# A change to a kernel

A Trainium2 kernel in raw Bass. Each change is traced through the code before it is run; then its result is given, and at the end why.

## The inputs

From the reference program:

~~~python
D_MODEL = 1024
BATCH = 1
SEQ = 256
DEPTH = 1
N_MEM = 256
SSD_EXPAND = 2
D_INNER = SSD_EXPAND * D_MODEL
SSD_HEAD_DIM = 64
SSD_HEADS = D_INNER // SSD_HEAD_DIM
SSD_GROUPS = 4
SSD_STATE = 128
CONV_WIDTH = 4
SSD_CHUNK = 128
XBC_DIM = D_INNER + 2 * SSD_GROUPS * SSD_STATE
MLA_HEADS = 16
QK_NOPE_DIM = 64
QK_ROPE_DIM = 32
QK_HEAD_DIM = QK_NOPE_DIM + QK_ROPE_DIM
V_HEAD_DIM = 64
Q_LORA_RANK = 384
KV_LORA_RANK = 256
ROPE_THETA = 10000.0
Q_BLOCK = 128
XA_HEADS = 4
XA_HEAD_DIM = D_MODEL // XA_HEADS
N_EXPERT_GROUPS = 4
EXPERTS_PER_GROUP = 8
N_EXPERTS = N_EXPERT_GROUPS * EXPERTS_PER_GROUP
TOP_K = 2
D_EXPERT = 256
RMS_EPS = 1e-6
IN_SPLITS = (D_INNER, XBC_DIM, SSD_HEADS, Q_LORA_RANK, KV_LORA_RANK, QK_ROPE_DIM, D_MODEL, D_MODEL)
IN_PROJ_DIM = D_INNER + XBC_DIM + SSD_HEADS + Q_LORA_RANK + KV_LORA_RANK + QK_ROPE_DIM + 2 * D_MODEL
PLE_DIM = 256
MIX_WIDTH = D_MODEL
HG_WIDTH = D_MODEL // 2
HG_HEADS = 4
HG_DK = HG_WIDTH // HG_HEADS
HG_CHUNK = 64
def setup_inputs(seed=0):
    out = dict(first_inputs(seed))
    for name, value in second_inputs(seed + 1).items():
        if name != "x":
            out[name + "_2"] = value
    return out
def setup_inputs(seed=0):
    import zlib
    import numpy as np
    out = dict(_drawn_inputs(seed))
    spreads = {}
    factors = {'ssd_norm': 3.183,
     'q_a_norm': 8.0,
     'kv_a_norm': 4.364,
     'norm_xattn': 5.792,
     'norm_mem': 3.575,
     'b_router_group': 22.523,
     'b_router_expert': 25.839,
     'hg_out_norm_2': 2.814,
     'norm_moe': 6.75,
     'sb_out_norm_2': 2.807}
    for name, (base, spread) in spreads.items():
        noise = np.random.default_rng([zlib.crc32(name.encode()), seed]).standard_normal(out[name].shape)
        drawn = base * np.exp(spread * noise) if base else spread * noise
        out[name] = jnp.asarray(drawn.astype(out[name].dtype))
    for name, factor in factors.items():
        out[name] = (out[name] * factor).astype(out[name].dtype)
    return out
~~~

## The kernel

This version passes the check below. Parts that the changes do not touch are left out, as marked.

~~~python
import numpy as np
import concourse.bass as bass
from concourse import mybir
F32 = mybir.dt.float32
F32R = mybir.dt.float32r
I32 = mybir.dt.int32
U8 = mybir.dt.uint8
ALU = mybir.AluOpType
ACT = mybir.ActivationFunctionType
AX = mybir.AxisListType
KB = 1024
NEG = -1.0e30
EPS = 1e-6
NRAW = 4
PIECE = 2048
# ... lines 16 to 24 left out
    def did(self, name, *label, by=1):
        self.count[name] = self.count.get(name, 0) + by
        if label:
            self.value[label] = name, self.count[name]
        return self.sem(name), by
# ... lines 30 to 39 left out
    def wait_ge(self, sem, n):
        if sem is None:
            assert isinstance(self.e, Idle), n
            return
        key = sem.name
        if self.done.get(key, 0) < n:
            self.done[key] = n
            self.e.wait_ge(sem, n)
# ... lines 48 to 67 left out
    def take(self, *use, among=(0, 1, 2, 3, 4, 5, 6, 7)):
        i = self.turn.get(among, 0)
        self.turn[among] = i + 1
        b = among[i % len(among)]
        n = self.uses.get(b, 0)
        self.uses[b] = n + 1
        self.of[use] = b
        self.marks.value["emptied", *use] = f"{self.name}{b}", n + 1
        return self.tiles[b], (self.marks.sem(f"{self.name}{b}"), n)
    def ps(self, *use):
        return self.tiles[self.of[use]]
    def emptied(self, *use):
        return self.marks.did(f"{self.name}{self.of[use]}")
# ... lines 81 to 169 left out
def build(nc, I, out, parts, vectors):
# ... lines 171 to 181 left out
    hi = [sb(f"whi{i}", [128, PIECE], F32R) for i in range(3)]
    lo = [sb(f"wlo{i}", [128, PIECE], F32R) for i in range(3)]
# ... lines 184 to 188 left out
    T8, T8b = sb("T8", [128, 8, 256], F32), sb("T8b", [128, 8, 256], F32)
    cst_at = at[0]
    cst, ones = sb("cst", [128, 896], F32), sb("ones", [128, 128], F32)
# ... lines 192 to 213 left out
    did, at_, now = marks.did, marks.at, marks.now
    bank, sbank, dbank, tbank, ebank = (Banks(marks, psum, n) for n in ("bank", "sbank", "dbank", "tbank", "ebank"))
# ... lines 216 to 225 left out
    first = {name: p[0] for name, p in place.items()}
    moe0, moe1 = first["e_gate"], first["hz"]
    expert = {(n, e): i for n in ("gate", "up", "down") for e, i in enumerate(place["e_" + n])}
    ffn = {(n, c): i for n in ("gate", "up", "down") for c, i in enumerate(place["f_" + n])}
# ... lines 230 to 326 left out
    sq, sk = R("sq", [128, 4, 256], F32, 16 * KB), R("sk", [128, 4, 256], F32, 20 * KB)
# ... lines 328 to 333 left out
    XP, r1 = R("XP", [128, 8, 256], F32, 0), R("r1", [128, 256], F32, 74 * KB)
# ... lines 335 to 337 left out
    Sps = [six(T8b), R("Sp1", [128, 4, 384], F32, 34 * KB)[:, :, :]]
    MIh, MIl = R("MIh", [128, 8, 256], F32R, 62 * KB), R("MIl", [128, 8, 256], F32R, 0)
    mx = R("mx", [128, 8, 256], F32, 48 * KB)
# ... lines 341 to 343 left out
    fah = [R(f"ffnah{j}", [128, 2, 256], F32R, (44 + 2 * j) * KB) for j in range(2)]
    fal = [R(f"ffnal{j}", [128, 2, 256], F32R, (48 + 2 * j) * KB) for j in range(2)]
    sqb, pp = R("sqb", [128, 8, 256], F32, 40 * KB), R("pp", [128, 8, 256], F32, 0)
    ff, pg = R("ff", [128, 8, 256], F32, 52 * KB), R("pg", [128, 8, 256], F32, 60 * KB)
    id4 = ident.unsqueeze(1).broadcast_to([128, 4, 128])
    nqk4 = n_qk.unsqueeze(1).broadcast_to([128, 4, 128])
    SC = 96.0 ** -0.5
    ru2 = ru[:, :].unsqueeze(1).broadcast_to([128, 2, 256])
    rh2 = rs[:, 256:512].unsqueeze(1).broadcast_to([128, 2, 256])
# ... lines 353 to 358 stand in the diff
            for k in range(kt):
                if ready is not None:
                    w.wait_ge(*ready(k))
                pe.matmul(ps, h(k), xh(k), start=start and k == 0, stop=False, skip_group_check=loose)
                pe.matmul(ps, h(k), xl(k), start=False, stop=False, skip_group_check=loose)
                t = pe.matmul(ps, l(k), xh(k), start=False, stop=stop and k == kt - 1, skip_group_check=loose)
            return t
        def chunk(name, c, xh, xl, kt, ready, nt=2, banks=bank, among=(0, 1, 2, 3, 4, 5, 6, 7), between=None):
            i = first[name] + c
            h, l = split_of(i)
            ps, free = banks.take(name, c, among=among)
            w.wait_ge(*free)
            w.wait_ge(*at_("split", i))
            for j in range(nt):
                if j and between is not None:
                    between()
                t = triple(ps[:, 256 * j:256 * j + 256], lambda k: h[:, k, 128 * j:128 * j + 128], lambda k: l[:, k, 128 * j:128 * j + 128],
                           lambda k: xh[:, k, :], lambda k: xl[:, k, :], kt, ready)
            t.then_inc(*did("w_used", "used", i))
        def chunks_late(name, cs, xh, xl, kt, ready, late):
            pss = {}
            for part in (range(late), range(late, kt)):
                for c in cs:
# ... lines 382 to 387 left out
                    for j in range(2):
                        d, f = pss[c][:, 256 * j:256 * j + 256], slice(128 * j, 128 * j + 128)
                        for k in part:
                            w.wait_ge(*ready(k))
# ... lines 392 to 396 left out
        def chunk_tok(name, c, xh, xl, kt, ready, banks=bank):
            i = first[name] + c
            h, l = split_of(i)
            ps, free = banks.take(name, c)
            w.wait_ge(*free)
            w.wait_ge(*at_("split", i))
            for j in range(2):
                t = triple(ps[:, 256 * j:256 * j + 256], lambda k: xh[:, k, 128 * j:128 * j + 128], lambda k: xl[:, k, 128 * j:128 * j + 128],
                           lambda k: h[:, k, :], lambda k: l[:, k, :], kt, ready)
            t.then_inc(*did("w_used", "used", i))
        def norm_sum(nm, nt, ng=1, banks=bank):
            ps, free = banks.take(nm, "ms")
            v = T8[:, 0:ng * nt, :].rearrange("p (g k) n -> p g k n", g=ng)
            m = nt if nt % 2 else 1
            w.wait_ge(*free)
            w.wait_ge(*at_(nm, "squares"))
# ... lines 413 to 421 stand in the diff
                w.wait_ge(*ready(k))
                for j in range(2):
                    t = pe.matmul(ps[:, 256 * j:256 * j + 256], wt[:, k, 128 * j:128 * j + 128], x[:, k, :],
                                  start=n == j == 0, stop=n == 7, skip_group_check=True)
            t.then_inc(*did("w_used", "used", i))
        def row_sum(nm, ps, acc):
            w.wait_ge(*at_(nm, "acc"))
            for h in range(2):
                t = pe.matmul(ps, ones[:, :], acc[:, h, :], start=h == 0, stop=h == 1)
            return t
        w.wait_ge(*at_("ones"))
        def u_ready(k):
            return at_("n_mix", "lo", k // 2)
        def slim(i, ps):
            wt = plain_of(i)
            w.wait_ge(*at_("loaded", i))
            for k in range(8):
                w.wait_ge(*at_("n_mix", "x", k))
                t = pe.matmul(ps, wt[:, k, :], XP[:, k, :], start=k == 0, stop=k == 7)
            t.then_inc(*did("w_used", "used", i))
        ps, free = bank.take("dt")
        slim(first["dt"], ps[:, 0:256])
        ps, free = bank.take("n_mix", "ms")
        row_sum("n_mix", ps[:, 0:256], T8).then_inc(*did("norm_pe", "n_mix", "ms"))
        for c in range(2):
            chunk_plain(first["lora"] + c, XP, lambda k: at_("n_mix", "x", k), "lora", c, banks=bank)
        ps, free = bank.take("ckv_kpe")
        w.wait_ge(*free)
        for j, name in enumerate(("ckv", "kpe")):
            slim(first[name], ps[:, 256 * j:256 * j + 256])
        ps, free = bank.take("dtk")
# ... lines 453 to 510 left out
        for _ in side:
# ... lines 512 to 522 left out
        for q in range(4):
# ... lines 524 to 528 left out
            w.wait_ge(*at_("n_qa", "lo", 0))
# ... lines 530 to 542 left out
        for q in range(2):
            i = first["kv_b"] + q
            h, l = split_of(i)
            w.wait_ge(*at_("n_ckv", "lo", 0))
# ... lines 547 to 685 left out
        lg_ps, free = bank.take("lg")
# ... lines 687 to 696 left out
        ps, free = bank.take("n_moe", "ms")
        w.wait_ge(*free)
        w.wait_ge(*at_("n_moe", "acc"))
# ... lines 700 to 702 left out
        t.then_inc(*did("norm_pe", "n_moe", "ms"))
# ... lines 704 to 711 left out
        ps, free = bank.take("count")
# ... lines 713 to 717 left out
        ps, free = bank.take("rank")
# ... lines 719 to 740 left out
        def pre2_sum():
# ... lines 742 to 744 left out
            row_sum("n_pre2", ps[:, 256:512], sqb).then_inc(*did("norm_pe", "n_pre2", "ms"))
# ... lines 746 to 748 left out
        ps, free = ebank.take("rcol")
# ... lines 750 to 753 left out
        t.then_inc(*did("norm_pe", "n_pre2", "turned"))
# ... lines 755 to 794 left out
        def stick_z(g):
            w.wait_ge(*at_("emptied", "sk", 1))
            w.wait_ge(*at_("emptied", "sq", 1))
            for hl in range(4):
# ... lines 799 to 803 left out
                pe.matmul(ps[:, 256:384], sk[o:o + 64, tl, 128:256], sq[o:o + 64, tl, 128:256]).then_inc(*did("sb_pe", "sz", hd))
# ... lines 805 to 827 left out
        def half_norm_sum(nm, k0):
            ps, free = ebank.take(nm, "ms")
            w.wait_ge(*free)
            w.wait_ge(*at_(nm, "squares"))
            for k in range(4):
                t = pe.matmul(ps[:, 0:256], ones[:, :], T8[:, k0 + k, :], start=k == 0, stop=k == 3)
            t.then_inc(*did("norm_pe", nm, "ms"))
        chunk("sk", 0, XUh, XUl, 8, None, banks=ebank)
        hgrn_diag()
        hgrn_scores(0)
        chunk("sk", 1, XUh, XUl, 8, None, banks=ebank)
        hgrn_scores(1)
        chunk_tok("hv", 0, XUh, XUl, 8, None, banks=ebank)
        hgrn_scores(2)
        stick_z(0)
        chunk_tok("hv", 1, XUh, XUl, 8, None, banks=ebank)
        hgrn_scores(3)
        stick_z(1)
        chunk_tok("sv", 0, XUh, XUl, 8, None, banks=ebank)
        hgrn_scores(4)
        stick_rem(0)
        chunk_tok("sv", 1, XUh, XUl, 8, None, banks=ebank)
# ... lines 850 to 852 left out
        chunk("hg", 0, XUh, XUl, 8, None, banks=ebank)
        hgrn_scores(7)
        stick_out(0)
        stick_out(1)
        hgrn_out()
        chunk("hg", 1, XUh, XUl, 8, None, banks=ebank, between=lambda: half_norm_sum("n_sb", 4))
        half_norm_sum("n_hg", 0)
        chunk_plain(first["w_out2"], T8b, lambda k: at_("mi", "x", k // 2), "w_out2", 0, ks=(4, 5, 6, 7, 0, 1, 2, 3))
        for c in range(1, 4):
# ... lines 862 to 868 stand in the diff
            h, l = split_of(i)
            ps, free = ebank.take("ffn", n, c, among=(0, 1, 2, 3))
            w.wait_ge(*free)
            w.wait_ge(*at_("split", i))
            for j in range(2):
                t = triple(ps[:, 256 * j:256 * j + 256], lambda k: h[:, k, 128 * j:128 * j + 128], lambda k: l[:, k, 128 * j:128 * j + 128],
                           lambda k: XUh[:, k, :], lambda k: XUl[:, k, :], 8, ready)
            t.then_inc(*did("w_used", "used", i))
        def ffn_down(c):
            i = ffn["down", c]
            h, l = split_of(i)
            for _, free in yb:
                w.wait_ge(*free)
            w.wait_ge(*at_("split", i))
            w.wait_ge(*at_("ffn", "lo", c))
            for d in range(8):
                ps = yb[d // 2][0][:, 256 * (d % 2):256 * (d % 2) + 256]
                t = triple(ps, lambda k: h[:, k, 128 * d:128 * d + 128], lambda k: l[:, k, 128 * d:128 * d + 128],
                           lambda k: fah[c % 2][:, k, :], lambda k: fal[c % 2][:, k, :], 2, start=c == 0 and d % 2 == 0, stop=c == 10, loose=True)
# ... lines 888 to 894 stand in the diff
        row_sum("n_ffn", ps[:, 0:256], T8).then_inc(*did("norm_pe", "n_ffn", "ms"))
        for c in range(11):
            if c < 10:
                ffn_up("gate", c + 1)
                ffn_up("up", c + 1)
            ffn_down(c)
        i = first["ple_proj"]
        h, l = split_of(i)
        w.wait_ge(*at_("split", i))
        w.wait_ge(*at_("pt", "lo"))
        def ple_proj(q):
            ps, free = ebank.take("ple_proj", q, among=(0, 1, 2, 3))
# ... lines 907 to 916 left out
        ps, free = ebank.take("n_post2", "ms", among=(4, 5, 6, 7))
        w.wait_ge(*free)
        row_sum("n_post2", ps[:, 0:256], T8).then_inc(*did("norm_pe", "n_post2", "ms"))
        ple_proj(2)
        ple_proj(3)
        chunk_plain(first["ple_gate"], H, lambda k: at_("post2", k // 2), "ple_gate", 0, among=(4, 5, 6, 7))
        for c in (1, 2):
            chunk("ple_gate", c, XUh, XUl, 8, split_ready("hx"), banks=ebank, among=(4, 5, 6, 7))
# ... lines 925 to 936 left out
    def pe_dense(pe, w):
        for use in routed:
            w.wait_ge(*at_("emptied", *use))
        ps, free = dbank.take("dcombT", among=(0, 1, 2, 3))
# ... lines 941 to 945 left out
        ps, free = dbank.take("rrow", among=(0, 1, 2, 3))
# ... lines 947 to 953 left out
        for _, free in yb:
# ... lines 955 to 987 left out
    def pe_sparse(pe, w):
        for use in routed:
            w.wait_ge(*at_("emptied", *use))
# ... lines 991 to 1082 left out
    def pe_last(pe, w):
        w.wait_ge(*at_("last", "act"))
        w.wait_ge(*at_("last", "shs"))
        ps, free = tbank.take("turn", among=(0,))
        for k in range(2):
            t = pe.transpose(ps[:, 128 * k:128 * k + 128], shs[:, 128 * k:128 * k + 128], ident)
        t.then_inc(*did("last_pe", "last", "turn"))
# ... lines 1090 to 1093 left out
        for f in range(2):
            for k in range(2):
                for e in range(4):
# ... lines 1097 to 1101 left out
                    elif k == 1 and e == 3:
                        t.then_inc(*did("last_pe", "last", "down"))
        w.wait_ge(*at_("last", "pt"))
        for d in range(8):
# ... lines 1106 to 1108 left out
            if d % 2:
                t.then_inc(*did("last_pe", "last", "y", d // 2))
    def act_program(act):
# ... lines 1112 to 1117 left out
        def copy(out, in_, **kw):
            return act.activation(out, in_, ACT.Copy, **kw)
        def ahead(last, stop):
            while state["split"] <= last and state["split"] < stop:
                i = state["split"]
                state["split"] += 1
                if i in unsplit:
                    continue
                w.wait_ge(*at_("loaded", i))
                for t in split_since[i]:
                    if t is not None:
                        w.wait_ge(*at_(*t))
                r, h = raw_of(i), hi[turn_of(i) % 3]
                n = pieces[i][1] * pieces[i][2]
                copy(h[:, 0:n], r).then_inc(*did("w_hi", "hi", i))
        def upcoming(name, c, stop=moe0):
            ahead(first[name] + c + 2, stop)
        def norm(nm, src, nt, D, gain, src_at, free_at, ng=1, hs=None, banks=bank):
# ... lines 1136 to 1140 left out
            act.activation(T8[:, 0:m, :], src[:, 0:m, :], ACT.Square).then_inc(*did("norm_act", nm, "sq" if n % 2 == 0 else "squares"))
# ... lines 1142 to 1147 left out
            ps, r = banks.ps(nm, "ms"), rs[:, 0:256 * ng]
            table(LOGEXP)
            w.wait_ge(*at_(nm, "ms"))
            act.activation(r, ps[:, 0:256 * ng], ACT.Ln, scale=1.0 / D, bias=epsc).then_inc(*banks.emptied(nm, "ms"))
            w.wait_ge(*at_("emptied", nm, "ms"))
            act.activation(r, r, ACT.Exp, scale=-0.5).then_inc(*did("norm_act", nm, "r"))
            yield
            if hs is not None:
                for i, (k0, k1) in enumerate(cuts):
                    w.wait_ge(*at_(nm, "dst", i))
                    copy(hs[:, k0:k1, :], T8b[:, k0:k1, :]).then_inc(*did("norm_act", nm, "hi", i))
# ... lines 1159 to 1161 left out
        def square(nm, dst, src, c):
            act.activation(dst[:, 2 * c:2 * c + 2, :], src, ACT.Square).then_inc(*did("norm_act", nm, "sq", c))
        def root(nm, r, banks, D=1024):
            table(LOGEXP)
            w.wait_ge(*at_(nm, "ms"))
            act.activation(r, banks.ps(nm, "ms")[:, 0:256], ACT.Ln, scale=1.0 / D, bias=epsc).then_inc(*banks.emptied(nm, "ms"))
# ... lines 1168 to 1176 left out
        def evac(dst, *use, func=ACT.Copy, banks=bank):
            w.wait_ge(*at_("used", first[use[0]] + use[1]))
            act.activation(dst, halves(banks.ps(*use)), func).then_inc(*banks.emptied(*use))
# ... lines 1180 to 1288 left out
        for q in range(4):
            upcoming("q_b", q)
            w.wait_ge(*at_("qn", q))
            if q == 0:
                w.wait_ge(*at_("n_ya8", "lo", 1))
            copy(qn[:, 2 * q:2 * q + 2, :], halves(bank.ps("qn", q))).then_inc(*bank.emptied("qn", q))
            w.wait_ge(*at_("used", first["q_b"] + q))
            copy(qp[:, q, :], bank.ps("qp", q)[:, 0:256]).then_inc(*bank.emptied("qp", q))
        for q in range(2):
            upcoming("kv_b", q)
            for r in range(2):
# ... lines 1300 to 1305 left out
                copy(kn[1][64:128, a:a + 2, :], ps[64:128, :, :]).then_inc(*bank.emptied("kn", q, r))
            for j in range(2):
                w.wait_ge(*(at_("v", q, 0) if j == 0 else at_("used", first["kv_b"] + q)))
                copy(V[:, j, 512 * q:512 * q + 512], bank.ps("v", q, j)[:, :]).then_inc(*bank.emptied("v", q, j))
# ... lines 1310 to 1318 left out
        def turned_p(g):
# ... lines 1320 to 1322 left out
            for j in range(2):
                copy(PT0[:, 2 * j:2 * j + 2, :], halves(bank.ps("pT", g, j))).then_inc(*bank.emptied("pT", g, j))
            copy(PT1[:, :, :], halves(bank.ps("pT", g, 2), 4)).then_inc(*bank.emptied("pT", g, 2))
        def values(g):
            w.wait_ge(*at_("o", g))
            copy(OAh[:, 2 * g:2 * g + 2, :], halves(bank.ps("o", g))).then_inc(*did("mla_act", "mla", "oh", g))
# ... lines 1329 to 1352 left out
        for c in range(4):
            upcoming("mla_out", c)
            w.wait_ge(*at_("mix", "sum", c))
            copy(MXh[:, 2 * c:2 * c + 2, :], G[:, 2 * c:2 * c + 2, :]).then_inc(*did("mix_act", "mix", "hi", c))
# ... lines 1357 to 1380 left out
        for c in range(4):
            upcoming("xv", c)
            w.wait_ge(*at_("used", first["xv"] + c))
            copy(v2[:, :, 256 * c:256 * c + 256], halves(bank.ps("xv", c))).then_inc(*bank.emptied("xv", c))
        for mj in range(2):
            for r in range(2):
                w.wait_ge(*at_("xa_pT", mj, r))
                copy(PXT[mj][:, 2 * r:2 * r + 2, :], halves(bank.ps("xpT", mj, r))).then_inc(*bank.emptied("xpT", mj, r))
        for hd in range(4):
            w.wait_ge(*at_("xa_o", hd))
            copy(OXh[:, 2 * hd:2 * hd + 2, :], halves(bank.ps("xo_h", hd))).then_inc(*did("xa_act", "xa", "oh", hd))
        for c in range(4):
            upcoming("xo", c)
            w.wait_ge(*at_("n_xattn", "lo", 1))
# ... lines 1395 to 1401 left out
        w.wait_ge(*at_("n_moe", "ms"))
        sums = bank.ps("n_moe", "ms")[:, 0:8].rearrange("p (j n) -> p j n", j=2)[:, :, 0]
        act.activation(rmoe, sums, ACT.Ln, scale=1.0 / 1024, bias=epsc).then_inc(*bank.emptied("n_moe", "ms"))
        w.wait_ge(*at_("emptied", "n_moe", "ms"))
        act.activation(rmoe, rmoe, ACT.Exp, scale=-0.5).then_inc(*did("norm_act", "n_moe", "r"))
        w.wait_ge(*at_("n_moe", "r"))
        for q in range(2):
            for j in range(2):
                w.wait_ge(*at_("xtok", j, q))
                copy(XT[:, j, 512 * q:512 * q + 512], bank.ps("xtok", j, q)[:, :], scale=rmoe[:, j:j + 1]).then_inc(*bank.emptied("xtok", j, q))
# ... lines 1412 to 1429 left out
        w.wait_ge(*at_("last", "turn"))
        copy(aT[:, :, :], halves(tbank.ps("turn")[:, 0:256])).then_inc(*tbank.emptied("turn"))
        w.wait_ge(*at_("last", "down"))
        copy(Y[:, 0:512], tbank.ps("down", 0)[:, :]).then_inc(*tbank.emptied("down", 0))
        state["table"], state["split"] = LOGEXP, moe1
        end = len(pieces)
# ... lines 1436 to 1444 left out
        for c in range(4):
            for k in (2 * c, 2 * c + 1):
                t = act.activation(sqb[:, k, :], H[:, k, :], ACT.Square, scale=gf[:, k:k + 1])
            t.then_inc(*did("norm_act", "n_pre2", "sq", c))
        ahead(first["hq"] + 1, end)
        w.wait_ge(*at_("n_pre2", "ms"))
        ps = ebank.ps("n_pre2", "ms")
# ... lines 1452 to 1501 left out
        def keys(c):
            evac(sk[:, 2 * c:2 * c + 2, :], "sk", c, banks=ebank)
# ... lines 1504 to 1520 left out
        soft_z(1)
        tokens("sv", sv, 0)
        level(6)
        ahead(first["hg"] + 1, end)
        stick_a(0)
        tokens("sv", sv, 1)
        level(7)
        stick_a(1)
# ... lines 1529 to 1534 stand in the diff
                w.wait_ge(*at_(x, q))
                act.activation(T8[:, k:k + 2, :], halves(ebank.ps(x, q)), ACT.Square).then_inc(*did("norm_act", nm, "squares"))
            for q in range(2):
                for r in range(2):
                    k = k0 + 2 * q + r
# ... lines 1540 to 1560 stand in the diff
            gained("n_ffn", H, col["ffn_pre_norm_2"], c)
            upper_x("n_ffn", c)
        for c in range(4):
            square("n_ffn", T8, H[:, 2 * c:2 * c + 2, :], c)
        ahead(ffn["gate", 0] + 2, end)
        root("n_ffn", ru[:, :], ebank)
        w.wait_ge(*at_("dma", "p"))
        copy(PTh[:, :, :], pT[:, :, :]).then_inc(*did("ffn_act", "pt", "hi"))
        def ffn_act(c):
            s = c % 2
            ahead(ffn["gate", c] + 2, end)
            ahead(ffn["up", c] + 2, end)
            table(SILU)
            w.wait_ge(*at_("emptied", "ffn", "gate", c))
            act.activation(fhs[s][:, :, :], fhs[s][:, :, :], ACT.Silu).then_inc(*did("ffn_act", "ffn", "silu", c))
            w.wait_ge(*at_("emptied", "ffn", "up", c))
            if c > 1:
                w.wait_ge(*at_("used", ffn["down", c - 2]))
            copy(fah[s][:, :, :], fhs[s][:, :, :]).then_inc(*did("ffn_act", "ffn", "hi", c))
        ffn_act(0)
        for c in range(11):
            if c < 10:
                ffn_act(c + 1)
            ahead(ffn["down", c] + 2, end)
        table(LOGEXP)
        ahead(first["ple_proj"], end)
        for c in range(4):
            w.wait_ge(*at_("emptied", "ff", c))
            square("n_post2", T8, ff[:, 2 * c:2 * c + 2, :], c)
        ahead(first["ple_gate"] + 1, end)
        root("n_post2", rs[:, 0:256], ebank)
        for q in range(4):
            w.wait_ge(*(at_("ple_proj", q) if q < 3 else at_("used", first["ple_proj"])))
            copy(pp[:, 2 * q:2 * q + 2, :], halves(ebank.ps("ple_proj", q))).then_inc(*ebank.emptied("ple_proj", q))
        for c in range(4):
            w.wait_ge(*at_("post2", c))
            copy(XUh[:, 2 * c:2 * c + 2, :], H[:, 2 * c:2 * c + 2, :]).then_inc(*did("hx_act", "hx", "hi", c))
# ... lines 1598 to 1604 left out
    def act_dense(act, w, table):
# ... lines 1606 to 1608 left out
        for e in range(32):
            if e > 3:
                w.wait_ge(*at_("used", expert["down", e - 4]))
            w.wait_ge(*at_("used", expert["gate", e]))
            t = act.activation(dhs[e % 4][:, :, :], halves(dbank.ps("dup", "gate", e)), ACT.Silu)
            t.then_inc(*dbank.emptied("dup", "gate", e))
        table(LOGEXP)
        w.wait_ge(*at_("emptied", "dup", "gate", 31))
        act.activation(wsl[0:1, 15:16], ones[0:1, 0:1], ACT.Copy).then_inc(*did("last_act", "last", "act"))
    def act_sparse(act, w, copy, table):
        def gather(g):
            if g:
                w.wait_ge(*at_("used", expert["up", 4 * g - 1]))
            for q in range(2):
                w.wait_ge(*at_("gx", g, q))
                copy(Xg[:, 4 * q:4 * q + 4, :], halves(sbank.ps("gx", g, q), 4)).then_inc(*sbank.emptied("gx", g, q))
# ... lines 1625 to 1631 left out
        copy(combT[:, :], sbank.ps("combT")[:, 0:256]).then_inc(*sbank.emptied("combT"))
        marks.value["moe", "combT_out"] = marks.value["emptied", "combT"]
        table(SILU)
        for g in range(8):
# ... lines 1636 to 1639 left out
            if g == 7:
                t.then_inc(*did("last_act", "last", "act"))
# ... lines 1642 to 1645 left out
            if g == 0:
                w.wait_ge(*at_("moe", "posrow"))
                copy(posrow[:, :, :], halves(sbank.ps("posrow"))).then_inc(*sbank.emptied("posrow"))
# ... lines 1649 to 1652 left out
            copy(aT[:, :, :], halves(sbank.ps("turn", g)[:, 0:256])).then_inc(*sbank.emptied("turn", g))
# ... lines 1654 to 1656 left out
            copy(Y[:, 0:512], sbank.ps("down", g, 0)[:, :]).then_inc(*sbank.emptied("down", g, 0))
    def dve_program(dve):
        w = Once(dve)
        state = {"split": 0}
        def ahead(last, stop):
            while state["split"] <= last and state["split"] < stop:
                i = state["split"]
                state["split"] += 1
                if i in unsplit:
                    continue
                w.wait_ge(*at_("hi", i))
                r, h, l = raw_of(i), hi[turn_of(i) % 3], lo[turn_of(i) % 3]
                n = pieces[i][1] * pieces[i][2]
                dve.tensor_tensor(l[:, 0:n], r, h[:, 0:n].bitcast(F32), ALU.subtract).then_inc(*did("w_lo", "split", i))
        def upcoming(name, c, stop=moe0):
            ahead(first[name] + c + 2, stop)
        def rest(l, src, h):
            return dve.tensor_tensor(l, src, h.bitcast(F32), ALU.subtract)
        def norm(nm, src, nt, D, gain, dst, src_at, free_at, ng=1, hl=None):
# ... lines 1676 to 1680 left out
            if m2 < n:
                dve.tensor_tensor(T8[:, m2:n, :], src[:, m2:n, :], src[:, m2:n, :], ALU.mult).then_inc(*did("norm_dve", nm, "sq2"))
                w.wait_ge(*at_(nm, "sq2"))
            w.wait_ge(*at_(nm, "sq" if n % 2 == 0 else "squares"))
            v = T8[:, 0:n, :].rearrange("p (g k) n -> p g k n", g=ng)
            m = nt
            while m > 1 and m % 2 == 0:
                m //= 2
                t = dve.tensor_tensor(v[:, :, 0:m, :], v[:, :, 0:m, :], v[:, :, m:2 * m, :], ALU.add)
                if m % 2 == 0 and m > 1:
                    t.then_inc(*did("norm_dve"))
                    w.wait_ge(*now("norm_dve"))
                else:
                    t.then_inc(*did("norm_dve", nm, "squares"))
            w.wait_ge(*at_("dma", "const"))
            dve.tensor_tensor(T8b[:, 0:k1, :], src[:, 0:k1, :], gain[:, 0:k1].unsqueeze(2).broadcast_to([128, k1, 256]),
                              ALU.mult).then_inc(*did("norm_dve", nm, "gain1"))
# ... lines 1698 to 1701 left out
            for i, (k0, k1) in enumerate(cuts):
# ... lines 1703 to 1705 left out
                dve.tensor_tensor(dst[:, k0:k1, :], T8b[:, k0:k1, :], rs[:, 256 * g:256 * g + 256].unsqueeze(1).broadcast_to([128, k1 - k0, 256]),
                                  ALU.mult).then_inc(*did("norm_dve", nm, "dst", i))
            if hl is not None:
                for i, (k0, k1) in enumerate(cuts):
                    w.wait_ge(*at_(nm, "hi", i))
                    rest(hl[1][:, k0:k1, :], T8b[:, k0:k1, :], hl[0][:, k0:k1, :]).then_inc(*did("norm_dve", nm, "lo", i))
# ... lines 1712 to 1714 left out
        def lower_x(nm, c):
            f = slice(2 * c, 2 * c + 2)
            w.wait_ge(*at_(nm, "hi", c))
            rest(XUl[:, f, :], XP[:, f, :], XUh[:, f, :]).then_inc(*did("norm_dve", nm, "lo", c))
        def add_square(nm, acc, c):
            if c == 0:
                return
            w.wait_ge(*at_(nm, "sq", c))
            if c > 1:
                w.wait_ge(*at_(nm, "acc", c - 1))
            dve.tensor_tensor(acc[:, 0:2, :], acc[:, 0:2, :], acc[:, 2 * c:2 * c + 2, :], ALU.add).then_inc(*did("norm_dve", nm, "acc", c))
            if c == 3:
                marks.value[nm, "acc"] = marks.value[nm, "acc", 3]
        def add_squares(nm, acc):
            w.wait_ge(*at_(nm, "sq", 0))
            for c in range(1, 4):
                add_square(nm, acc, c)
        def scaled(dst, *use, banks=ebank):
            w.wait_ge(*at_("used", first[use[0]] + use[1]))
            dve.tensor_tensor(dst, halves(banks.ps(*use)), ru2, ALU.mult).then_inc(*banks.emptied(*use))
        def post(nm, x, gain, c, label):
            f = slice(2 * c, 2 * c + 2)
            dve.tensor_tensor(x[:, f, :], x[:, f, :], rs2, ALU.mult).then_inc(*did("norm_dve"))
            w.wait_ge(*now("norm_dve"))
            for k in (2 * c, 2 * c + 1):
                t = dve.scalar_tensor_tensor(out=H[:, k, :], in0=x[:, k, :], scalar=gain[:, k:k + 1], in1=H[:, k, :], op0=ALU.mult, op1=ALU.add)
            t.then_inc(*did("norm_dve", label, c))
        for c in range(4):
            f = slice(2 * c, 2 * c + 2)
            w.wait_ge(*at_("dma", "x", c))
            dve.tensor_tensor(T8[:, f, :], H[:, f, :], H[:, f, :], ALU.mult).then_inc(*did("norm_dve", "n_mix", "sq", c))
            if c:
                w.wait_ge(*at_("n_mix", "sq", 0))
# ... lines 1748 to 1762 left out
        for c in range(4):
            f = slice(2 * c, 2 * c + 2)
            w.wait_ge(*at_("n_mix", "x", 2 * c + 1))
            dve.tensor_tensor(T8b[:, f, :], XP[:, f, :], ru2, ALU.mult).then_inc(*did("norm_dve", "n_mix", "dst", c))
# ... lines 1767 to 1773 left out
        w.wait_ge(*at_("ones"))
# ... lines 1775 to 1777 left out
        for c in range(4):
            f = slice(2 * c, 2 * c + 2)
            w.wait_ge(*at_("n_mix", "hi", c))
            rest(XUl[:, f, :], T8b[:, f, :], XUh[:, f, :]).then_inc(*did("norm_dve", "n_mix", "lo", c))
# ... lines 1782 to 2042 left out
        for c in range(4):
            upcoming("xo", c)
            residual("xo", c)
            if c == 3:
                w.wait_ge(*at_("emptied", "xo", 3))
                dve.tensor_tensor(T8b[:, 6:8, :], H[:, 6:8, :], col["norm_moe"][:, 6:8].unsqueeze(2).broadcast_to([128, 2, 256]),
                                  ALU.mult).then_inc(*did("norm_dve", "n_moe", "x", 3))
            if c:
                w.wait_ge(*at_("n_moe", "sq", 0))
# ... lines 2052 to 2099 left out
        ps = bank.ps("rank")
# ... lines 2101 to 2137 left out
        for j in range(4):
            w.wait_ge(*at_("last", "y", j))
            dve.tensor_tensor(H[:, 2 * j:2 * j + 2, :], H[:, 2 * j:2 * j + 2, :], halves(psum[4 + j]), ALU.add).then_inc(
                *did("joined", "moe", "added", j))
        state["split"] = moe1
        end = len(pieces)
        for i in range(2):
# ... lines 2145 to 2147 left out
            dve.tensor_tensor(T8[:, f, :], H[:, f, :], H[:, f, :], ALU.mult).then_inc(*did("norm_dve", "n_final", "sq"))
# ... lines 2149 to 2151 left out
        w.wait_ge(*at_("n_final", "sq"))
        dve.tensor_tensor(T8[:, 0:4, :], T8[:, 0:4, :], T8[:, 4:8, :], ALU.add).then_inc(*did("norm_dve"))
        w.wait_ge(*now("norm_dve"))
        dve.tensor_tensor(T8[:, 0:2, :], T8[:, 0:2, :], T8[:, 2:4, :], ALU.add).then_inc(*did("norm_dve", "n_final", "acc"))
# ... lines 2156 to 2159 left out
        w.wait_ge(*at_("n_pre2", "ms"))
        w.wait_ge(*at_("n_final", "r_2"))
        dve.scalar_tensor_tensor(out=ru[:, :], in0=ebank.ps("n_pre2", "ms")[:, 256:512], scalar=1.0 / 1024, in1=ru[:, :],
                                 op0=ALU.mult, op1=ALU.mult).then_inc(*ebank.emptied("n_pre2", "ms"))
# ... lines 2164 to 2167 left out
        dve.tensor_tensor(ru[:, :], r1[:, :], rs[:, 0:256], ALU.mult).then_inc(*did("norm_dve", "n_pre2", "r"))
# ... lines 2169 to 2195 left out
        dve.tensor_scalar(rcol8, rows, 0.125, None, ALU.mult).then_inc(*did("norm_dve", "n_pre2", "col8"))
# ... lines 2197 to 2239 left out
        def hgrn_scores(lv):
            if lv == 7:
                w.wait_ge(*at_("hsc", 7))
                dve.tensor_copy(SC0[:, :, 128:256], halves(ebank.ps("hsc", 7), 4)).then_inc(*ebank.emptied("hsc", 7))
                return
            mk = masks[:, 128 * lv:128 * lv + 128].unsqueeze(1).broadcast_to([128, 4, 128])
            for j in range(2):
                w.wait_ge(*at_("hsc", lv, j))
                w.wait_ge(*(at_("emptied", "hsc", lv - 1, j) if lv else at_("emptied", "hdiag", j)))
                dve.copy_predicated(diag[j], mk, halves(ebank.ps("hsc", lv, j), 4)).then_inc(*ebank.emptied("hsc", lv, j))
# ... lines 2250 to 2276 left out
        for j in range(2):
            w.wait_ge(*at_("hdiag", j))
            dve.tensor_tensor(diag[j], halves(ebank.ps("hdiag", j), 4), id4, ALU.mult).then_inc(*ebank.emptied("hdiag", j))
# ... lines 2280 to 2302 left out
        stick_rem(0)
        stick_sp(1)
        weigh(6)
        ahead(first["hg"] + 1, end)
        spread(7)
        hgrn_scores(5)
        stick_rem(1)
        weigh(7)
# ... lines 2311 to 2316 stand in the diff
        for i in (2, 3):
# ... lines 2318 to 2323 stand in the diff
        for i in (0, 1):
            f = slice(2 * i, 2 * i + 2)
            dve.tensor_tensor(T8b[:, f, :], T8b[:, f, :], rh2, ALU.mult).then_inc(*did("mi_dve"))
        w.wait_ge(*now("mi_dve"))
        for i in (0, 1):
# ... lines 2329 to 2349 stand in the diff
        for c in range(4):
            lower_x("n_ffn", c)
        add_squares("n_ffn", T8)
        ahead(ffn["gate", 0] + 2, end)
        w.wait_ge(*at_("pt", "hi"))
        rest(PTl[:, :, :], pT[:, :, :], PTh[:, :, :]).then_inc(*did("ffn_dve", "pt", "lo"))
        def ffn_dve(c):
            s = c % 2
            ahead(ffn["gate", c] + 2, end)
            ahead(ffn["up", c] + 2, end)
            w.wait_ge(*at_("used", ffn["gate", c]))
            w.wait_ge(*at_("n_ffn", "r"))
            if c > 1:
                w.wait_ge(*at_("ffn", "lo", c - 2))
            dve.tensor_tensor(fhs[s][:, :, :], halves(ebank.ps("ffn", "gate", c)), ru2, ALU.mult).then_inc(*ebank.emptied("ffn", "gate", c))
            w.wait_ge(*at_("ffn", "silu", c))
            w.wait_ge(*at_("used", ffn["up", c]))
            dve.tensor_tensor(fhs[s][:, :, :], fhs[s][:, :, :], halves(ebank.ps("ffn", "up", c)), ALU.mult).then_inc(*ebank.emptied("ffn", "up", c))
            w.wait_ge(*at_("ffn", "hi", c))
            w.wait_ge(*at_("emptied", "ffn", "up", c))
            rest(fal[s][:, :, :], fhs[s][:, :, :], fah[s][:, :, :]).then_inc(*did("ffn_dve", "ffn", "lo", c))
        ffn_dve(0)
        for c in range(11):
            if c < 10:
                ffn_dve(c + 1)
            ahead(ffn["down", c] + 2, end)
        ahead(first["ple_proj"], end)
        for c in range(4):
            w.wait_ge(*(at_("ffn_y", c) if c < 3 else at_("used", ffn["down", 10])))
            dve.tensor_tensor(ff[:, 2 * c:2 * c + 2, :], halves(ebank.ps("ff", c)), ru2, ALU.mult).then_inc(*ebank.emptied("ff", c))
            if c:
                w.wait_ge(*at_("n_post2", "sq", 0))
                add_square("n_post2", T8, c - 1)
# ... lines 2383 to 2387 left out
        for c in range(4):
            f = slice(2 * c, 2 * c + 2)
            w.wait_ge(*at_("hx", "hi", c))
            rest(XUl[:, f, :], H[:, f, :], XUh[:, f, :]).then_inc(*did("ffn_dve", "hx", "lo", c))
        ahead(first["ple_gate"] + 2, end)
        def last(f, c):
# ... lines 2394 to 2406 left out
    def dve_dense(dve, w):
# ... lines 2408 to 2412 left out
        for e in range(32):
            x = dhs[e % 4][:, :, :]
            w.wait_ge(*at_("emptied", "dup", "gate", e))
            w.wait_ge(*at_("used", expert["up", e]))
            dve.tensor_tensor(x, x, halves(dbank.ps("dup", "up", e)), ALU.mult).then_inc(*dbank.emptied("dup", "up", e))
# ... lines 2418 to 2422 left out
        dve.memset(shs[:, :], 0.0).then_inc(*did("last_dve", "last", "shs"))
        dve.memset(PT[:, :], 0.0).then_inc(*did("last_dve", "last", "pt"))
    def dve_sparse(dve, w):
# ... lines 2426 to 2435 left out
        for g in range(8):
# ... lines 2437 to 2444 left out
            else:
                t.then_inc(*did("last_dve", "last", "shs"))
# ... lines 2447 to 2454 left out
            if g == 7:
                t.then_inc(*did("last_dve", "last", "pt"))
# ... lines 2457 to 2462 left out
    def pool_program(pool):
        w = Once(pool)
        pool.memset(ones[:, :], 1.0).then_inc(*did("in_pool", "ones"))
# ... lines 2466 to 2480 left out
        w.wait_ge(*at_("n_ckv", "lo", 0))
# ... lines 2482 to 2486 left out
        w.wait_ge(*at_("mix", "lo", 3))
# ... lines 2488 to 2525 left out
    with nc.Block() as block:
        @block.tensor
        def _(e):
            pe_program(e)
        @block.scalar
        def _(e):
            act_program(e)
        @block.vector
        def _(e):
            dve_program(e)
        @block.gpsimd
        def _(e):
            pool_program(e)
        @block.sync
        def _(e):
# ... lines 2541 to 2546 left out
    I = {k: np.asarray(v) for k, v in inputs.items()}
# ... lines 2548 to 2563 left out
~~~

## The check

Each version is built for the chip and then run in the instruction-level simulator with its race detector on. The run must end, and the outputs must be finite and agree with the reference within bounds. A version can fail by a data race, a semaphore race, a deadlock, NaN or inf, wrong values, a read of memory that it has not written, or a refusal by the build. The simulator fills memory that was never written with NaN and refuses most reads of bytes that still belong to an earlier tile.

## Change 1, to the kernel above

~~~diff
--- before.py
+++ after.py
@@ -353,6 +353,9 @@
     rs2 = rs[:, 0:256].unsqueeze(1).broadcast_to([128, 2, 256])
     def halves(ps, a=2):
         return ps[:, :].rearrange("p (a n) -> p a n", a=a)
+    def constant_products(pe, ps, n):
+        for _ in range(n):
+            pe.matmul(ps, ones[:, :], ones[:, :])
     def pe_program(pe):
         w = Once(pe)
         def triple(ps, h, l, xh, xl, kt, ready=None, start=True, stop=True, loose=False):
@@ -413,9 +416,13 @@
             for k in range(m):
                 t = pe.matmul(ps[:, 0:256 * ng], ones[:, :], v[:, :, k, :], start=k == 0, stop=k == m - 1)
             t.then_inc(*did("norm_pe", nm, "ms"))
-        def chunk_plain(i, x, ready, *use, among=(0, 1, 2, 3, 4, 5, 6, 7), ks=(0, 1, 2, 3, 4, 5, 6, 7), banks=ebank):
-            ps, free = banks.take(*use, among=among)
-            w.wait_ge(*free)
+        def chunk_plain(i, x, ready, *use, among=(0, 1, 2, 3, 4, 5, 6, 7), ks=(0, 1, 2, 3, 4, 5, 6, 7), banks=ebank,
+                        bank_=None):
+            if bank_ is None:
+                ps, free = banks.take(*use, among=among)
+                w.wait_ge(*free)
+            else:
+                ps = bank_
             w.wait_ge(*at_("loaded", i))
             wt = plain_of(i)
             for n, k in enumerate(ks):
@@ -862,7 +869,15 @@
             chunk("w_out2", c, MIh, MIl, 8, lambda k: at_("mi", "lo", k // 4), banks=ebank)
         ps, free = ebank.take("n_post1", "ms")
         w.wait_ge(*free)
-        row_sum("n_post1", ps[:, 0:256], T8).then_inc(*did("norm_pe", "n_post1", "ms"))
+        constant_products(pe, ps[:, 256:384], 2)
+        w.wait_ge(*at_("n_post1", "acc", 2))
+        w.wait_ge(*at_("n_post1", "sq", 3))
+        for n, k in enumerate((0, 1, 6, 7)):
+            t = pe.matmul(ps[:, 0:256], ones[:, :], T8[:, k, :], start=n == 0, stop=n == 3)
+        t.then_inc(*did("norm_pe", "n_post1", "ms"))
+        ps, free = ebank.take("ffn", "gate", 0, among=(0, 1, 2, 3))
+        w.wait_ge(*free)
+        constant_products(pe, ps[:, 0:128], 12)
         yb = [ebank.take("ff", j, among=(4 + j,)) for j in range(4)]
         def ffn_up(n, c, ready=None):
             i = ffn[n, c]
@@ -888,7 +903,7 @@
                 if c == 10 and d in (1, 3, 5):
                     t.then_inc(*did("ffn_pe", "ffn_y", d // 2))
             t.then_inc(*did("w_used", "used", i))
-        chunk_plain(ffn["gate", 0], XP, lambda k: at_("n_ffn", "x", k), "ffn", "gate", 0, among=(0, 1, 2, 3))
+        chunk_plain(ffn["gate", 0], XP, lambda k: at_("n_ffn", "x", k), "ffn", "gate", 0, bank_=ps)
         ffn_up("up", 0, split_ready("n_ffn"))
         ps, free = ebank.take("n_ffn", "ms", among=(0, 1, 2, 3))
         w.wait_ge(*free)
@@ -1529,6 +1544,7 @@
         table(SILU)
         w.wait_ge(*at_("emptied", "hg", 0))
         act.activation(hg[:, 0:2, :], hg[:, 0:2, :], ACT.Silu).then_inc(*did("mi_act", "mi", "silu", 0))
+        ahead(first["w_out2"] + 1, end)
         for nm, x, k0 in (("n_sb", "osb", 4), ("n_hg", "oh", 0)):
             for q in range(2):
                 k = k0 + 2 * q
@@ -1540,21 +1556,26 @@
                     t = copy(T8b[:, k, :], ebank.ps(x, q)[:, 256 * r:256 * r + 256], scale=mi_gain[:, k:k + 1])
                 t.then_inc(*ebank.emptied(x, q))
         root("n_sb", rs[:, 0:256], ebank, 512)
+        def upper_mix(i):
+            w.wait_ge(*at_("mi", "x", 2 * i))
+            w.wait_ge(*at_("mi", "x", 2 * i + 1))
+            copy(MIh[:, 4 * i:4 * i + 4, :], T8b[:, 4 * i:4 * i + 4, :]).then_inc(*did("mi_act", "mi", "hi", i))
+        upper_mix(1)
         root("n_hg", rs[:, 256:512], ebank, 512)
         table(SILU)
         w.wait_ge(*at_("emptied", "hg", 1))
         act.activation(hg[:, 2:4, :], hg[:, 2:4, :], ACT.Silu).then_inc(*did("mi_act", "mi", "silu", 1))
-        ahead(first["w_out2"] + 1, end)
-        for i in (1, 0):
-            w.wait_ge(*at_("mi", "x", 2 * i))
-            w.wait_ge(*at_("mi", "x", 2 * i + 1))
-            copy(MIh[:, 4 * i:4 * i + 4, :], T8b[:, 4 * i:4 * i + 4, :]).then_inc(*did("mi_act", "mi", "hi", i))
+        upper_mix(0)
         table(LOGEXP)
         for c in range(4):
             upcoming("w_out2", c, end)
-            evac(mx[:, 2 * c:2 * c + 2, :], "w_out2", c, banks=ebank)
-            w.wait_ge(*at_("emptied", "w_out2", c))
-            square("n_post1", T8, mx[:, 2 * c:2 * c + 2, :], c)
+            if c < 3:
+                evac(mx[:, 2 * c:2 * c + 2, :], "w_out2", c, banks=ebank)
+                w.wait_ge(*at_("emptied", "w_out2", c))
+                square("n_post1", T8, mx[:, 2 * c:2 * c + 2, :], c)
+            else:
+                w.wait_ge(*at_("used", first["w_out2"] + c))
+                square("n_post1", T8, halves(ebank.ps("w_out2", c)), c)
         root("n_post1", rs[:, 0:256], ebank)
         for c in range(4):
             w.wait_ge(*at_("post1", c))
@@ -2311,6 +2332,7 @@
         hgrn_scores(6)
         scaled(hg[:, 0:2, :], "hg", 0)
         hgrn_scores(7)
+        ahead(first["w_out2"] + 1, end)
         w.wait_ge(*at_("emptied", "osb", 0))
         w.wait_ge(*at_("emptied", "osb", 1))
         w.wait_ge(*at_("n_sb", "r"))
@@ -2318,6 +2340,10 @@
             f = slice(2 * i, 2 * i + 2)
             dve.tensor_tensor(T8b[:, f, :], T8b[:, f, :], rs2, ALU.mult).then_inc(*did("mi_dve", "mi", "x", i))
         scaled(hg[:, 2:4, :], "hg", 1)
+        def lower_mix(i):
+            w.wait_ge(*at_("mi", "hi", i))
+            rest(MIl[:, 4 * i:4 * i + 4, :], T8b[:, 4 * i:4 * i + 4, :], MIh[:, 4 * i:4 * i + 4, :]).then_inc(*did("mi_dve", "mi", "lo", i))
+        lower_mix(1)
         w.wait_ge(*at_("emptied", "oh", 0))
         w.wait_ge(*at_("emptied", "oh", 1))
         w.wait_ge(*at_("n_hg", "r"))
@@ -2329,21 +2355,21 @@
             f = slice(2 * i, 2 * i + 2)
             w.wait_ge(*at_("mi", "silu", i))
             dve.tensor_tensor(T8b[:, f, :], T8b[:, f, :], hg[:, f, :], ALU.mult).then_inc(*did("mi_dve", "mi", "x", i))
-        ahead(first["w_out2"] + 1, end)
-        for i in (1, 0):
-            w.wait_ge(*at_("mi", "x", 2 * i))
-            w.wait_ge(*at_("mi", "x", 2 * i + 1))
-            w.wait_ge(*at_("mi", "hi", i))
-            rest(MIl[:, 4 * i:4 * i + 4, :], T8b[:, 4 * i:4 * i + 4, :], MIh[:, 4 * i:4 * i + 4, :]).then_inc(*did("mi_dve", "mi", "lo", i))
+        lower_mix(0)
         for c in range(2):
             upcoming("w_out2", c, end)
         gf = col["norm_final"]
         for k in range(8):
             dve.scalar_tensor_tensor(out=H[:, k, :], in0=H[:, k, :], scalar=gf[:, k:k + 1], in1=r1[:, :],
                                      op0=ALU.mult, op1=ALU.mult).then_inc(*did("norm_dve", "n_final", "h"))
-        for c in range(2, 4):
-            upcoming("w_out2", c, end)
-        add_squares("n_post1", T8)
+        upcoming("w_out2", 2, end)
+        w.wait_ge(*at_("n_post1", "sq", 0))
+        for c in (1, 2):
+            add_square("n_post1", T8, c)
+        upcoming("w_out2", 3, end)
+        w.wait_ge(*at_("n_post1", "sq", 3))
+        dve.tensor_copy(mx[:, 6:8, :], halves(ebank.ps("w_out2", 3))).then_inc(*ebank.emptied("w_out2", 3))
+        w.wait_ge(*at_("emptied", "w_out2", 3))
         w.wait_ge(*at_("n_post1", "r"))
         for c in range(4):
             post("n_post1", mx, col["attn_post_norm_2"], c, "post1")
~~~

### Trace

1. The hunks, in order.
 - `constant_products(pe, ps, n)`: n fp32 matmuls of `ones` by `ones` into a PSUM slice.
 - `chunk_plain`: new `bank_`, which skips the take and the free wait.
 - PE n_post1: two constant products in columns 256:384, then four matmuls over T8 rows 0, 1, 6, 7 after waits on acc 2 and sq 3. The bank for ("ffn","gate",0) is taken before `yb`, and 12 products go into its columns 0:128.
 - PE gate 0 call: passes `bank_=ps`.
 - ACT: `ahead(first["w_out2"] + 1, end)` moves before the squares; `upper_mix(1)` moves before root n_hg; `upper_mix(0)` follows silu 1.
 - ACT w_out2 loop: for c = 3 it squares from PSUM and no longer evacuates.
 - DVE: `ahead` moves before the osb waits; `lower_mix(1)` follows `scaled(hg[:, 2:4, :], "hg", 1)`; `lower_mix(0)` comes after the x 0, 1 loop.
 - DVE tail: acc 1 and acc 2 only, then a copy of w_out2 3 from PSUM to `mx[:, 6:8, :]`.

2. Are the constant products legal? `ones` is [128,128] F32 in SBUF, so each output is 128 fp32 columns in one bank. Calling matmul without start and stop already occurs in `stick_z`. PE waits `at_("ones")` at its start, so `ones` is written. In the n_post1 bank the products follow `w.wait_ge(*free)`. The next group there begins with `start=n == 0`, and ACT reads only `[:, 0:256]`, after "ms". Matmuls complete in program order per the Trainium skill (TensorE page), so "ms" also implies that the products are finished and no bank collision remains.

3. Does gate 0 accumulate onto the 12 products? They leave has_written bits in columns 0:128. `chunk_plain` starts with `start=n == j == 0`, and the Trainium skill (PSUM page) says `first_mm` clears the bits of the whole 2 KiB bank on the quadrants written. So columns 0:256 are overwritten, and the j = 1 half finds clear bits and overwrites at n = 0. Values are right.

4. Which `ps` reaches `bank_=ps`? The outer name is last bound by `ps, free = ebank.take("ffn", "gate", 0, among=(0, 1, 2, 3))`. The `yb` comprehension does not bind it, and the functions that follow bind local names. `self.of[use]` is set with the key that `ffn_dve` reads. Taking it before `yb` changes no count: `yb` uses the turns (4,), (5,), (6,), (7,), disjoint from banks 0 to 3. The skipped free wait was done just before the products.

5. Can that free wait block? The earlier user of that bank is at latest n_post1 "ms" (emptied by ACT root after PE's "ms") or w_out2 3 (emptied by DVE after sq 3). Neither needs gate 0. No cycle.

6. The new sum. ACT squares give T8 0:2, 2:4, 4:6, 6:8. DVE waits sq 0, then acc 1 waits sq 1 and adds rows 2:4; acc 2 waits sq 2 and acc 1 and adds 4:6. Rows 0 and 1 then hold six rows' sum, and rows 6, 7 hold the last two. PE waits both `("n_post1", "acc", 2)` and `("n_post1", "sq", 3)`. All eight rows are counted once. The bare label "acc" is no longer set for n_post1, but its only printed reader was the removed `row_sum`.

7. w_out2 3. ACT waits "used" and squares from PSUM; fp32 read, [128,2,256] on both sides. Could DVE read the same bank at once? `w.wait_ge(*at_("n_post1", "sq", 3))` puts the copy after ACT's read, so no collision. The emptied increment now comes from DVE, once, matching the n+1 that `take` recorded; a later PE user waits for it. ACT skips its own emptied for c = 3, so the bank count is not doubled. The write to mx 6:8 precedes `post` through the wait on emptied w_out2 3. For c below 3, `post` is covered by the sq waits, since ACT waits emptied c before squaring.

8. The order in the w_out2 tail. ACT runs `upcoming(3)` before square 3, and DVE runs `upcoming(3)` before waiting sq 3. DVE's split there waits "hi", which ACT issues first, and ACT does not wait on acc. Nothing circular.

9. ACT's earlier `ahead`. It may wait "loaded" for piece w_out2+1 and its `split_since` labels. Could these need hg 1, whose middle `half_norm_sum("n_sb", 4)` needs the squares that now follow? Piece w_out2+0 goes through `chunk_plain`, so it takes no split. With three hi slots the displaced piece is at least three turns back, hence no later than hg 0, even if unsplit pieces count. PE finishes hg 0 before hgrn_out without those squares. Raw slots number four, so the freed one lies before hg 1. The definition of `split_since` is left out. DVE's moved `ahead` waits hi; ACT reaches it after emptied hg 0, which `scaled(hg[:, 0:2, :], "hg", 0)` has already given.

10. The moved mix halves. ACT: `upper_mix(1)` waits x 2 and x 3, which DVE makes after n_sb "r", given just before. DVE then does `scaled` hg 1, needing only PE, and waits hi 1. ACT's silu 1 waits emptied hg 1, already issued. DVE's rh2 step waits n_hg "r", which ACT issues after `upper_mix(1)`. Each wait refers to something earlier on the other queue.

11. `lower_mix` drops its own waits on "x". The same-engine read of T8b needs a semaphore; `("mi","hi",i)` comes from ACT after it waited x 2i and x 2i+1, so it closes through ACT. Counts on mi_dve become x2, x3, lo1, two unlabelled, x0, x1, lo0; `now("mi_dve")` covers the two multiplications. `chunk_plain` waits x 2, 3, 0, 1, rising. PE's chunk 1 waits lo 0 first and that covers lo 1.

12. Which bytes are written earlier? `MIh[:, 4:8]` is 66 to 70 KB and `MIl[:, 4:8]` is 4 to 8 KB of the shared region. Is anyone still reading them? x 2 follows n_sb "r", which follows PE's n_sb "ms", issued after stick_out and hgrn_out; those reads are complete. DVE itself has passed hgrn_scores(7). What may still run includes the second half of hg 1, reading XUh, XUl and weights, and PE's n_hg sum behind it, reading `ones` and T8. For MIl, `scaled` hg 1 waits "used" of hg 1, so hg 1 is over. For MIh an overlap with XUh, XUl or the hi/lo slots would matter; hi and lo are separate `sb` buffers, and XUh's and XUl's allocation is left out. No printed line shows an overlap.

13. Weighing: no fault was found in bank counts, sums, waits or queue order. The riskiest access is `upper_mix(1)` writing MIh while hg 1 may still run; the PE order behind n_sb "ms" closes it for the printed readers. The next is the DVE copy of w_out2 3, closed by the wait on sq 3. The version is forecast to pass.

Verdict before the run: it passes the check (chance of passing: 86 in 100).

### Result

The version passed the check. It also gave the right result on a Trainium2 chip.

## Why change 1 passed

A near version failed with a data race:

~~~text
PsumBankConflict: PSUM bank conflict (core 0): Activation READ(ps2) and the earlier DVE READ(ps2) both use PSUM bank 2, partitions 0-31, and nothing orders them: the earlier instruction is DVE instruction #701 and engine Activation is only synchronized with DVE instructions through #689.
Prior Instruction I-12629 : DVE TensorCopy wait:S[s_w_used]>=185 out=[dt.float32@mx_200_set+1536:[[2048, 128], [1, 512]]] in=[dt.float32@ps2_set:[[512, 128], [1, 512]]]  update:S[s_norm_dve]++1
[cut]
~~~

From that version to this one:

~~~diff
--- before.py
+++ after.py
@@ -2368,7 +2368,7 @@
             add_square("n_post1", T8, c)
         upcoming("w_out2", 3, end)
-        w.wait_ge(*at_("used", first["w_out2"] + 3))
-        dve.tensor_copy(mx[:, 6:8, :], halves(ebank.ps("w_out2", 3))).then_inc(*did("norm_dve", "post1", "last"))
-        w.wait_ge(*at_("post1", "last"))
+        w.wait_ge(*at_("n_post1", "sq", 3))
+        dve.tensor_copy(mx[:, 6:8, :], halves(ebank.ps("w_out2", 3))).then_inc(*ebank.emptied("w_out2", 3))
+        w.wait_ge(*at_("emptied", "w_out2", 3))
         w.wait_ge(*at_("n_post1", "r"))
         for c in range(4):
~~~

The place most easily broken is the last `w_out2` chunk. ACT now squares it straight from PSUM with `square("n_post1", T8, halves(ebank.ps("w_out2", c)), c)`, and DVE copies the same bank into `mx[:, 6:8, :]`. Two engines read one bank and quadrant. The PSUM page of the Trainium skill counts reads against reads as a collision, and the message reports such a pair, so the two agree.

The line that keeps it right is DVE's `w.wait_ge(*at_("n_post1", "sq", 3))`, met only after ACT's square has completed.

In the near version DVE waited for `at_("used", first["w_out2"] + 3)`, which only says that PE had finished. The printed `TensorCopy` with `wait:S[s_w_used]>=185`, reading `ps2_set`, fits that copy. ACT waits on the same `used` mark, so nothing ordered the two reads. The Activation instruction is cut from the message; it is likely the square.

In this version the copy also carries `ebank.emptied("w_out2", 3)`, so the bank is released after both readers. The unchanged kernel had one PSUM reader there: ACT's `evac`, with the square taken from `mx`.

The trace in hindsight. The forecast was right. Step 7 decided it: it asked whether DVE could read the bank together with ACT and closed that with the wait on `sq` 3, which is the line the near version lacked. Step 6's row count holds: rows 0 and 1 carry six rows' sum, and rows 6 and 7 add the other two. Step 11's order on `mi_dve` recounts correctly. Step 9 rested partly on the left-out `split_since`, and step 12 on the left-out allocation of `XUh` and `XUl`; the pass settles both doubts for the simulator. The right result on the chip shows no harm there, though it is no proof of every schedule.

To carry over. When a change lets a second engine read a PSUM bank directly, check that its wait names the other reader's completion and not only the matmul's, since two reads of one bank and quadrant also conflict. Check too that the bank is released after the later reader.
